# A change to a kernel

A Trainium2 kernel in raw Bass. Each change is traced through the code before it is run; then its result is given, and at the end why.

## The inputs

From the reference program:

~~~python
D_MODEL = 1024
BATCH = 1
SEQ = 512
DEPTH = 2
CHUNK = 64
RMS_EPS = 1e-6
S5_WIDTH = 512
S5_GROUP_CH = 16
S5_GROUPS = S5_WIDTH // S5_GROUP_CH
S5_STATE = 64
ML_HEADS = 4
ML_HEAD_DIM = 128
ML_WIDTH = ML_HEADS * ML_HEAD_DIM
ML_CONV = 4
AB_IN = S5_WIDTH + 3 * ML_WIDTH
AB_OUT = S5_WIDTH + ML_WIDTH
SWA_Q_HEADS = 16
SWA_KV_HEADS = 2
SWA_GROUP = SWA_Q_HEADS // SWA_KV_HEADS
SWA_HEAD_DIM = 64
SWA_WINDOW = 128
SWA_WIN_CHUNKS = SWA_WINDOW // CHUNK
SWA_QKV = (SWA_Q_HEADS + 2 * SWA_KV_HEADS) * SWA_HEAD_DIM
N_REL_BUCKETS = 32
REL_MAX_DIST = 128
D_FF = 2816
FFN_CONV = 3
N_EVEN = (DEPTH + 1) // 2
N_ODD = DEPTH // 2
kernel_name = 'hybrid_s5_mlstm_swa_convffn'
~~~

## The kernel

This version passes the check below. Parts that the changes do not touch are left out, as marked.

~~~python
from contextlib import ExitStack
import numpy as np
import concourse.bass as bass
from concourse import mybir
P = 128
SEQ = 512
DM = 1024
KB = DM // P
D_FF = 2816
FJ = D_FF // P
HEADS = 4
SB = SEQ // P
GROUPS, GCH, STATE = 32, 16, 64
PAIRS = GROUPS // 2
CH = P // GCH
NCH = SEQ // CH
SUP = 8
QH, AHD, WIN = 16, 64, 64
# ... lines 19 to 24 left out
T_IN, T_QK = 0, 12
T_O = 13
# ... lines 27 to 37 left out
O_IN, O_O, O_GLU, O_OUT = 0, 12, 16, 20
O_UP = [28, 98]
O_DN = [O_UP[0] + 2 * FJ, O_UP[1] + 2 * FJ]
O_QKV = O_DN[0] + KB
O_WO = O_QKV + NQKV
assert O_WO + KB == O_UP[1]
# ... lines 44 to 49 stand in the diff
for _n, _w in (("g_mix0", KB), ("g_ffn0", KB), ("g_mix1", KB), ("g_ffn1", KB), ("g_fin", KB),
               ("fw0", 4 * FJ), ("fw1", 4 * FJ), ("mlw", 4 * HEADS), ("mlb", HEADS), ("mlg", HEADS),
               ("bqkv", NQKV), ("sink", QH // 2), ("bgate", 1), ("ddiag", GROUPS),
# ... lines 53 to 65 left out
class Steps:
    def __init__(self, sem):
        self.sem, self.n, self.i, self.per = sem, 0, None, 0
    def up(self, ins):
        ins.then_inc(self.sem, 1)
        self.n += 1
# ... lines 72 to 78 left out
def build(nc, wstream, xT, params, bc, consts, band, outT, u_scratch):
# ... lines 80 to 82 left out
    def sem(name):
        return ctx.enter_context(nc.semaphore(name))
    top = [nc.sbuf_base + (-nc.sbuf_base) % 64]
    def at(name, shape, offset, dt=f32):
        return nc.alloc_sbuf_tensor_at(name, shape, dt, offset=offset)
    def size(shape):
        return (int(np.prod(shape[1:])) * 4 + 63) // 64 * 64
    def sb(name, shape, dt=f32):
# ... lines 91 to 101 left out
    ones = sb("ones", [P, P])
# ... lines 103 to 105 left out
    ssum_at = top[0]
# ... lines 107 to 109 left out
    def col(name, j=0, parts=P):
        o = COLS[name][0] + j
        return prm[0:parts, o:o + 1]
    def cols(name, parts=P):
        o, n = COLS[name]
        return prm[0:parts, o:o + n]
    base = top[0]
    end = nc.sbuf_usable_end
    def plan(*items, start=base):
        o, out = start, []
        for name, shape, dt in items:
            out.append(at(name, shape, o, dt))
            o += size(shape)
        assert o <= end, (items[0][0], o - end)
        return out
# ... lines 125 to 130 left out
    F2 = [P, PAIRS, P]
    F4 = [P, 2, PAIRS, P]
    (ff, gg, qT, kT, uc, uperm, xchi, xclo, sigo, xs, ksb) = plan(
# ... lines 134 to 140 stand in the diff
    xc_at = v_at + 8192
    sigo_at = xc_at + 2 * 8192
    toep = at("toep", [P, CH, GROUPS, GCH], gg_at)
# ... lines 144 to 149 left out
    ysb = at("ysb", [P, 2, CH, 8, GCH], m1_at + 8192)
    vT = at("vT", [P, HEADS, SEQ], v_at)
    hsq = at("hsq", [P, SEQ], v_at)
# ... lines 153 to 159 stand in the diff
    hb = at("hb", [P, 2, SEQ], xc_at + 8192 + 4096)
# ... lines 161 to 181 stand in the diff
        ("aq", [P, 8, SEQ], f32), ("akd", [P, 2, WIN + SEQ], f32), ("avT", [P, WIN + SEQ], f32),
        ("vwin", [P, NC, P], f32), ("bandsb", [P, 8, P], f32), ("sbuf2", [P, 2, 4, KW], f32),
# ... lines 184 to 187 left out
    bank = [ctx.enter_context(nc.psum_tensor(f"bank{b}", [P, SEQ], f32)) for b in range(8)]
# ... lines 189 to 193 left out
    out_freed = sem("out_freed")
    params_in, con_in, bc_in, band_in = sem("params_in"), sem("con_in"), sem("bc_in"), sem("band_in")
# ... lines 196 to 199 left out
    mean_done, rstd_done, rms_done = sem("mean_done"), sem("rstd_done"), sem("rms_done")
    xhi_done, xlo_done = sem("xhi_done"), sem("xlo_done")
    dve_step, act_step, pool_step = sem("dve_step"), sem("act_step"), sem("pool_step")
    conv_done, silu_done, a_done, ahi_done, alo_done = (sem(n) for n in (
        "conv_done", "silu_done", "a_done", "ahi_done", "alo_done"))
    u_saved, u_back = sem("u_saved"), sem("u_back")
    s5_recip, prep_done = sem("s5_recip"), sem("prep_done")
# ... lines 207 to 210 left out
    dt_done, g_built, lam_sq = sem("dt_done"), sem("g_built"), sem("lam_sq")
    k_ready, k_copied, k_final, toep_clear, toep_built = (sem(n) for n in (
        "k_ready", "k_copied", "k_final", "toep_clear", "toep_built"))
    m1_ready, m1_copied = sem("m1_ready"), sem("m1_copied")
    s5in_ready, s5in_copied, scan_done = sem("s5in_ready"), sem("s5in_copied"), sem("scan_done")
    qk_ready, gates_ready, gates_copied, fsel_ready = (sem(n) for n in (
        "qk_ready", "gates_ready", "gates_copied", "fsel_ready"))
    absf_done, expf_done, lnf_done, rows_done, sum_rows, emrow_done = (sem(n) for n in (
        "absf_done", "expf_done", "lnf_done", "rows_done", "sum_rows", "emrow_done"))
    acol_ready, acol_copied, vtok_ready, vtok_copied = (sem(n) for n in (
        "acol_ready", "acol_copied", "vtok_ready", "vtok_copied"))
    nmb_ready, emb_ready, e_done, sc_ready, w_done, w_used = (sem(n) for n in (
# ... lines 223 to 229 left out
    x_back, cdiag_set = sem("x_back"), sem("cdiag_set")
    g0_done, g_mid, q_done, q_evac, k_evac, f_done = (sem(n) for n in (
# ... lines 232 to 238 stand in the diff
        "asc_ready", "asc_read", "asc_done", "aexp_done", "anorm_done", "apt_ready", "apt_copied", "ao_ready"))
    asum_inv = sem("asum_inv")
# ... lines 241 to 247 left out
    def wait_tile_used(eng, t):
        if isinstance(t, tuple):
            eng.wait_ge(tile_used, t[1] * t[2] + used_count(t[0]))
        elif t == T_QK:
            eng.wait_ge(qk_ready, 8)
        elif t in (T_GLU, T_GLU + 1):
            eng.wait_ge(glu_ready, 2 * (t - T_GLU + 1))
        else:
            eng.wait_ge(tile_used, used_count(t))
    @block.sync
    def _(sp):
# ... lines 259 to 278 left out
        def load(t, s, need):
            sp.wait_ge(lo_done, need)
            sp.dma_start(raw[:, s, :], wstream[t]).then_inc(raw_in[s], 16)
        def loads(t0, t1):
            with sp.Fori(t0 // 2, t1 // 2) as r:
                need0, need1 = sp.snap(r * 2 - 1), sp.snap(r * 2)
                sp.wait_ge(lo_done, need0)
                sp.dma_start(raw[:, 0, :], pairs_of[r, 0]).then_inc(raw_in[0], 16)
                sp.wait_ge(lo_done, need1)
                sp.dma_start(raw[:, 1, :], pairs_of[r, 1]).then_inc(raw_in[1], 16)
        sp.dma_start(bcp[:, :, :], bc).then_inc(bc_in, 16)
        for t in range(4, 9):
            load(t, t % RAWS, t - 1)
        sp.wait_ge(out_freed, 4)
        sp.dma_start(u_scratch.rearrange("m p s c -> p m (s c)"), uperm[:, :, :]).then_inc(u_saved, 16)
# ... lines 294 to 305 stand in the diff
        for t in range(CH):
            sp.dma_start(toep[(CH - 1 - t) * GCH:P, t, :, :],
                         ksb[0:(t + 1) * GCH, :, :]).then_inc(toep_built, 16)
        load(21, 1, 20)
        sp.wait_ge(yb_done, HEADS)
        sp.wait_ge(galo_done, 4)
        sp.dma_start(h[:, :, :], xT).then_inc(x_back, 16)
# ... lines 313 to 329 left out
    def _(pool):
        steps = Steps(pool_step)
        G = nc.gpsimd
        def do(ins):
            steps.up(ins)
        def settle():
            pool.wait_ge(pool_step, steps.value())
# ... lines 337 to 345 left out
        def add_square(n, m):
            pool.wait_ge(sq_done, n + 1)
            if m == 0:
                pool.wait_ge(mean_done, n // KB)
                G.tensor_copy(ssum[:, :], sq[:, m % 2, :]).then_inc(acc_done, 1)
            else:
# ... lines 352 to 360 stand in the diff
            if s2 is None:
# ... lines 362 to 392 stand in the diff
        ts(PP[:, 0, :], W[:, 0, :], 1.0 / 720, ALU.mult, 1.0 / 120, ALU.add)
        ts(PP[:, 1, :], W[:, 1, :], 1.0 / 720, ALU.mult)
# ... lines 395 to 403 left out
        for k in range(EXPM_LOG + 1):
# ... lines 405 to 407 left out
            if k < EXPM_LOG:
                ts(C[:, 0, :], M[:, 0, :], 2.0, ALU.add)
                tt(Uu, M, both(M[:, 1, :]), ALU.mult)
# ... lines 411 to 424 stand in the diff
        BB = bcp[:, 0:2, :].rearrange("p r (a b) -> p r a b", b=GCH)
        def wide(ap):
            return ap.unsqueeze(1).unsqueeze(3).to_broadcast([P, 2, PAIRS, GCH])
        def g_step(s, src, br, bi, last=None):
            tt(T5, src, wide(br), ALU.mult)
            tt(U5, src, wide(bi), ALU.mult)
            settle()
            tt(gg[:, 0, :, s * GCH:(s + 1) * GCH], T5[:, 0], U5[:, 1], ALU.subtract)
            ins = G.tensor_tensor(gg[:, 1, :, s * GCH:(s + 1) * GCH], T5[:, 1], U5[:, 0], ALU.add)
            steps.up(ins) if last is None else ins.then_inc(last, 1)
            if last is None:
                settle()
# ... lines 437 to 443 stand in the diff
        for n in (1, 2, 4):
            q_re, q_im = (qq[:, r, n - 1, :].unsqueeze(1).unsqueeze(1).to_broadcast([P, 2, n, PAIRS])
# ... lines 446 to 451 left out
            ins.then_inc(q_done, 1) if n == 4 else steps.up(ins)
# ... lines 453 to 456 left out
        for s in range(4, CH):
# ... lines 458 to 481 stand in the diff
        last = slice((CH - 1) * GCH, CH * GCH)
        tt(ff[:, 0, :, last], T5[:, 0], U5[:, 1], ALU.add)
# ... lines 484 to 519 stand in the diff
            p4 = pbuf[:, w % 4, :, 0:KW - 1]
# ... lines 521 to 527 left out
    def _(act):
        steps = Steps(act_step)
        A = nc.scalar.activation
        def split_hi(t, i=0, per=0):
            act.wait_ge(raw_in[t % RAWS], i * (8 * per) + 16 * (t // RAWS + 1))
            if t >= RING:
                wait_tile_used(act, (t - RING, i, per) if per else t - RING)
            A(whi[:, t % RING, :], raw[:, t % RAWS, :], ACT.Copy).then_inc(hi_done, 1)
        def square(src, n, slot, i=0, per=0):
# ... lines 537 to 563 left out
        for k in range(KB):
            act.wait_ge(x_in[k], 16)
            A(xhi[:, k, :], xin[:, k, :], ACT.Copy, scale=col("g_mix0", k)).then_inc(xhi_done, 1)
            t, part = k // 2, slice(512 * (k % 2), 512 * (k % 2) + 512)
            act.wait_ge(raw_in[t % RAWS] if k % 2 else half_in[t], 16 * (t // RAWS + 1) if k % 2 else 16)
            A(whi[:, t, part], raw[:, t % RAWS, part], ACT.Copy).then_inc(hi_done if k % 2 else half_hi, 1)
            if k == 0:
                act.wait_ge(params_in, 16)
                A(sm[:, 39, :], cols("ldt"), ACT.Exp).then_inc(dt_done, 1)
        for m in range(KB):
# ... lines 574 to 580 stand in the diff
                act.wait_ge(mconv_done, m + 1)
                if m:
                    act.wait_ge(xclo_done, m)
                A(xcf[:, :], bank[7][:, :], ACT.Silu).then_inc(xcf_done, 1)
                act.wait_ge(xcf_done, m + 1)
                A(xchi[:, m, :], xcf[:, :], ACT.Copy).then_inc(xchi_done, 1)
        act.wait_ge(c_negated, 1)
        act.wait_ge(pads_set, 1)
        for f in range(2):
# ... lines 590 to 629 stand in the diff
        def decay(hd, s):
# ... lines 631 to 637 stand in the diff
                act.wait_ge(hms_ready, hd)
# ... lines 639 to 641 left out
            A(dsq[:, hd % 2, :], bank[NUM_BANK[hd] + 1][:, :], ACT.Square, scale=DEN_SCALE ** 0.5).then_inc(dsq_done, 1)
        def head_factor(hd):
            act.wait_ge(hms_added, hd + 1)
            steps.up(A(dsq[:, hd % 2, :], dsq[:, hd % 2, :], ACT.Ln, scale=float(DM // P)))
            act.wait_ge(act_step, steps.value())
# ... lines 647 to 671 left out
        for hd in range(HEADS):
# ... lines 673 to 794 left out
    def _(dve):
        steps = Steps(dve_step)
        V = nc.vector
        def settle():
            dve.wait_ge(dve_step, steps.value())
        def split_lo(t, i=0, per=0):
            dve.wait_ge(hi_done, i * per + (t + 1))
            V.tensor_tensor(wlo[:, t % RING, :], raw[:, t % RAWS, :], whi[:, t % RING, :].bitcast(f32),
                            ALU.subtract).then_inc(lo_done, 1)
# ... lines 804 to 809 left out
        for k in range(KB):
# ... lines 811 to 817 left out
            V.tensor_tensor(wlo[:, t, part], raw[:, t % RAWS, part], whi[:, t, part].bitcast(f32),
                            ALU.subtract).then_inc(lo_done if k % 2 else half_lo, 1)
        dve.wait_ge(params_in, 16)
        for m in range(KB):
            dve.wait_ge(sq_done, m + 1)
            if m:
                dve.wait_ge(acc_done, m)
                V.tensor_tensor(ssum[:, :], ssum[:, :], sq[:, m % 2, :], ALU.add).then_inc(acc_done, 1)
            else:
                V.tensor_copy(ssum[:, :], sq[:, 0, :]).then_inc(acc_done, 1)
# ... lines 828 to 834 stand in the diff
        def wide(ap):
            return ap.unsqueeze(1).unsqueeze(3).to_broadcast([P, 2, PAIRS, GCH])
        t5, u5 = gtmp, bank[5][:, :].rearrange("p (r j i) -> p r j i", r=2, i=GCH)
        qp = bank[4][:, 0:2 * SUP * PAIRS].rearrange("p (r k j) -> p r k j", r=2, j=PAIRS)
        def g_step(s):
            steps.up(V.tensor_tensor(t5[:, :, :, :], gg[:, :, :, 0:GCH], wide(qp[:, 0, s - 1, :]), ALU.mult))
            steps.up(V.tensor_tensor(u5, gg[:, :, :, 0:GCH], wide(qp[:, 1, s - 1, :]), ALU.mult))
            settle()
            part = slice(s * GCH, (s + 1) * GCH)
            steps.up(V.tensor_tensor(gg[:, 0, :, part], t5[:, 0], u5[:, 1], ALU.subtract))
            V.tensor_tensor(gg[:, 1, :, part], t5[:, 1], u5[:, 0], ALU.add).then_inc(g_mid, 1)
# ... lines 846 to 851 stand in the diff
            settle()
            part = slice(s * GCH, (s + 1) * GCH)
            steps.up(V.tensor_tensor(ff[:, 0, :, part], rtmp[:, 0, 0], rtmp[:, 1, 1], ALU.add))
            V.tensor_tensor(ff[:, 1, :, part], rtmp[:, 0, 1], rtmp[:, 1, 0], ALU.subtract).then_inc(f_done, 1)
            settle()
            dve.wait_ge(f_done, s + 1)
# ... lines 858 to 871 stand in the diff
            m = t % 4
            if t < 4:
                V.tensor_tensor(uperm[:, m, :].rearrange("p (s c) -> p c s", s=CH),
                                src[:, :].rearrange("p (c s) -> p c s", s=CH),
                                rstd[:, :].rearrange("p (c s) -> p c s", s=CH), ALU.mult).then_inc(out_freed, 1)
            elif t < 8:
# ... lines 878 to 888 left out
                for w in (2, 1, 0):
# ... lines 890 to 892 left out
                    if w:
                        steps.up(ins)
                ins.then_inc(mconv_done, 1)
# ... lines 896 to 942 stand in the diff
        V.tensor_copy(acol[:, :, :], bank[4][:, 0:SB * HEADS].rearrange("p (s h) -> p s h", h=HEADS)
# ... lines 944 to 946 left out
        V.tensor_tensor(ksb[0:GCH, :, :], ksb[0:GCH, :, :], skip, ALU.add).then_inc(k_final, 1)
        dve.wait_ge(k_final, 1)
        out_gate(2)
# ... lines 950 to 963 stand in the diff
            dve.wait_ge(sigo_done, hd + 1)
            V.scalar_tensor_tensor(out=hb[:, hd % 2, :], in0=bank[NUM_BANK[hd]][:, :], scalar=col("mlg", hd),
# ... lines 966 to 970 left out
        def head_sum(hd):
            dve.wait_ge(hms_ready, hd + 1)
            dve.wait_ge(floor_done, hd + 1)
            V.tensor_tensor(dsq[:, hd % 2, :], dsq[:, hd % 2, :], bank[3][:, :], ALU.add).then_inc(hms_added, 1)
# ... lines 975 to 978 left out
        def head_lo(hd):
# ... lines 980 to 987 stand in the diff
                weights(SB * hd + 1)
                head_gate(hd - 1)
            weights(SB * hd + 2)
            if hd == 0:
                split_lo(T_O + 3 + RING)
            if hd >= 2:
# ... lines 994 to 1023 stand in the diff
        head_sum(HEADS - 1)
        head_scale(HEADS - 1)
        head_lo(HEADS - 1)
        for m in range(4):
            dve.wait_ge(gahi_done, m + 1)
            V.tensor_tensor(xlo[:, m, :], ga[:, m, :], xhi[:, m, :].bitcast(f32),
                            ALU.subtract).then_inc(galo_done, 1)
# ... lines 1031 to 1220 left out
    def _(pe):
        MM = nc.tensor.matmul
# ... lines 1223 to 1227 left out
        def product(t, o, i=0, per=0, fresh=None, frees=False):
            pe.wait_ge(lo_done, i * per + (t + 1))
            if o >= 4:
                pe.wait_ge(out_freed, i * per + (o - 3))
            for b in range(KB):
                if fresh is not None:
                    pe.wait_ge(fresh[0], fresh[1] + b + 1)
                ins = block3(bank[o % 4][:, :], t % RING, b, xhi[:, b, :], xlo[:, b, :], b == 0, b == KB - 1)
                if frees and b < KB - 1:
                    ins.then_inc(x_free, 1)
            ins.then_inc(tile_used, 1)
# ... lines 1239 to 1241 left out
        def transpose(dst, src, k):
            return nc.tensor.transpose(dst, src, ident[0:k, 0:k])
        pe.wait_ge(consts_set, 1)
        for _ in range(12):
# ... lines 1246 to 1255 left out
        def project(t, o):
            pe.wait_ge(lo_done, t + 1)
            need = max([k + 1 for k in range(o) if IN_BANK[k] == IN_BANK[o]] + [0])
            if need:
                pe.wait_ge(out_freed, need)
            for b in range(KB):
                ins = block3(bank[IN_BANK[o]][:, :], t % RING, b, xhi[:, b, :], xlo[:, b, :],
                             b == 0, b == KB - 1)
            ins.then_inc(tile_used, 1)
# ... lines 1265 to 1268 left out
        for b in range(8):
# ... lines 1270 to 1273 left out
                pe.wait_ge(q_evac, hd + 1)
            block3(bank[QK_BANK[hd]][:, :], T_QK % RING, b, xchi[:, hd, :], xclo[:, hd, :], True,
# ... lines 1276 to 1301 stand in the diff
            for g in range(GROUPS):
                p0, j = STATE * (g % 2), g // 2
# ... lines 1304 to 1335 stand in the diff
        ins.then_inc(acol_ready, 1)
        def broadcast_max(hd):
            if hd:
                pe.wait_ge(e_done, SB * hd)
# ... lines 1340 to 1357 left out
        def s5_output(q):
# ... lines 1359 to 1364 left out
            for j in range(4 * q, 4 * q + 4):
                for r in range(2):
                    for f in range(2):
                        half = slice(STATE * f, STATE * f + STATE)
# ... lines 1369 to 1371 left out
        def s5_transposes(half):
            pe.wait_ge(y_copied, 2 * half + 2)
            for k in range(2):
                if half:
                    pe.wait_ge(gelu_done, k + 1)
                for t in range(4 * k, 4 * k + 4):
                    src = ysb[:, half, t, :, :].rearrange("p j i -> p (j i)")
# ... lines 1379 to 1388 left out
        for hd in range(HEADS):
            for s in range(SB):
# ... lines 1391 to 1399 left out
                MM(bank[NUM_BANK[hd] + 1][:, P * s:], ones[:, :], w, start=s == 0, stop=s == SB - 1).then_inc(w_used, 1)
# ... lines 1401 to 1406 left out
                if s == 2 and hd:
# ... lines 1408 to 1415 stand in the diff
        pe.wait_ge(dsq_done, HEADS - 1)
# ... lines 1417 to 1619 left out
    stream.insert(T_QK, np.concatenate(blocks, axis=1))
# ... lines 1621 to 1623 left out
    half = 4 * P
# ... lines 1625 to 1629 left out
        up = _tiles(a["ffn_w_up"][l])
# ... lines 1631 to 1689 left out
    u_scratch = nc.dram_tensor("u_scratch", (4, P, CH, NCH), dt, kind="Internal").ap()
# ... lines 1691 to 1694 left out
~~~

## The check

Each version is built for the chip and then run in the instruction-level simulator with its race detector on. The run must end, and the outputs must be finite and agree with the reference within bounds. A version can fail by a data race, a semaphore race, a deadlock, NaN or inf, wrong values, a read of memory that it has not written, or a refusal by the build. The simulator fills memory that was never written with NaN and refuses most reads of bytes that still belong to an earlier tile.

## Change 1, to the kernel above

~~~diff
--- before.py
+++ after.py
@@ -44,6 +44,8 @@
 RAWS, RING = 2, 4
 IN_BANK = (0, 1, 2, 3, 4, 5, 6, 0, 1, 2, 3, 0, 1, 2, 3, 0)
 QK_BANK = (1, 2, 3, 0)
+E_WIDTH = tuple(SEQ - P * s for s in range(SB))
+E_AT = tuple(sum(E_WIDTH[:s]) for s in range(SB))
 COLS = {}
 def _col(name, n):
     COLS[name] = (sum(w for _, w in COLS.values()), n)
@@ -134,7 +136,7 @@
         ("ff", F4, f32), ("gg", F4, f32), ("qT", [P, HEADS, SEQ], f32), ("kT", [P, HEADS, SEQ], f32),
         ("uc", [P, GROUPS, NCH], f32), ("uperm", [P, 4, SEQ], f32),
         ("xchi", [P, 4, SEQ], f32r), ("xclo", [P, 4, SEQ], f32r), ("sigo", [P, 4, SEQ], f32),
-        ("xs", [P, 2, PAIRS, NCH + 1], f32), ("ksb", [P, GROUPS, GCH], f32))
+        ("xs", [P, 2, PAIRS, NCH], f32), ("ksb", [P, GROUPS, GCH], f32))
     gg_at = base + size(F4)
     m1_at = base + 2 * size(F4)
     v_at = m1_at + 3 * 8192
@@ -153,7 +155,7 @@
     dsq = at("dsq", [P, 2, SEQ], v_at + 2048)
     vtok = at("vtok", [P, HEADS, SB, P], xc_at)
     yaf = at("yaf", [P, 4, SEQ], xc_at)
-    kt = at("kt", [P, SEQ], xc_at + 8192 + 2048)
+    kt = at("kt", [P, SEQ], gg_at + 12288)
     arow = at("arow", [HEADS, SEQ], xc_at + 8192 + 4096)
     fcum = at("fcum", [HEADS, SEQ], xc_at + 8192 + 6144)
     wbuf = at("wbuf", [P, 2, SEQ], xc_at + 8192)
@@ -161,21 +163,20 @@
     cdiag = at("cdiag", [P, 2, PAIRS, 2, GCH], sigo_at + 4096)
     nmrow = at("nmrow", [HEADS, SEQ], ssum_at - 4096)
     emrow = at("emrow", [32 + HEADS, SEQ], ssum_at - 2048)
-    qk2, aj2 = plan(("qk2", [P, 2 * PAIRS, SUP], f32), ("aj2", [P, 2 * PAIRS, SUP], f32), start=ssum_at)
-    tail = sigo_at + 8192 + size([P, 2, PAIRS, NCH + 1]) + 2048
-    bcp, xpad, cacc, xcf, ptmp, sm, qq, acol, ebuf = plan(
+    g8 = at("g8", [104, SEQ], ssum_at)
+    tail = sigo_at + 8192 + size([P, 2, PAIRS, NCH]) + 2048
+    bcp, xpad, cacc, xcf, ptmp, sm, qq, acol, turn = plan(
         ("bcp", [P, 4, PAIRS * GCH], f32), ("xpad", [P, 3 + SEQ], f32), ("cacc", [P, SEQ], f32),
         ("xcf", [P, SEQ], f32), ("ptmp", [P, 4, 256], f32), ("sm", [P, 40, PAIRS], f32),
         ("qq", [P, 2, SUP, PAIRS], f32), ("acol", [P, SB, HEADS], f32),
-        ("ebuf", [P, SB, SEQ], f32), start=tail)
+        ("turn", [P, 2, PAIRS, NCH], f32), start=tail)
     pt_at = tail + 4096 + 2112 + 2 * 2048
-    g8 = at("g8", [104, SEQ], pt_at + 4096 + 2560 + 1024 + 64)
+    ebuf = at("ebuf", [P, sum(E_WIDTH)], tail + 4096)
+    tprod = at("tprod", [P, 2, PAIRS // 2, NCH], gg_at)
+    uprod = at("uprod", [P, 2, PAIRS // 2, NCH], gg_at + 4096)
+    radius = at("radius", [P, PAIRS, NCH], gg_at + 8192)
     rtmp = at("rtmp", [P, 2, 2, PAIRS, GCH], tail + 4096 + 2112)
     lf = at("lf", [HEADS, SEQ], tail + 4096)
-    st1 = at("st1", [P, 2 * PAIRS, SUP], pt_at)
-    st2 = at("st2", [P, 2 * PAIRS, SUP], pt_at + 1024)
-    sv1 = at("sv1", [P, 2 * PAIRS, SUP], pt_at - 4096)
-    sv2 = at("sv2", [P, 2 * PAIRS, SUP], pt_at - 2048)
     fre, fim = ff[:, 0, :, :], ff[:, 1, :, :]
     gre, gim = gg[:, 0, :, :], gg[:, 1, :, :]
     (aq, akd, avT, vwin, bandsb, sbuf2, pbuf, ptb, ohi, olo, st) = plan(
@@ -232,7 +233,7 @@
         "g0_done", "g_mid", "q_done", "q_evac", "k_evac", "f_done"))
     kt_copied, kt_ready = sem("kt_copied"), sem("kt_ready")
     c_negated, f_last = sem("c_negated"), sem("f_last")
-    carry_done, sweep_done = sem("carry_done"), sem("sweep_done")
+    radius_set, turned, turned_scan = sem("radius_set"), sem("turned"), sem("turned_scan")
     kdup_in = sem("kdup_in")
     qkv_done, vwin_ready, vwin_copied = sem("qkv_done"), sem("vwin_ready"), sem("vwin_copied")
     asc_ready, asc_read, asc_done, aexp_done, anorm_done, apt_ready, apt_copied, ao_ready = (sem(n) for n in (
@@ -294,12 +295,16 @@
         load(9, 1, 8)
         load(10, 0, 9)
         sp.wait_ge(u_saved, 16)
+        def gather(s):
+            src = u_scratch.rearrange("m (g i) s c -> i (m g) s c", i=GCH)[:, :, CH - 1 - s, :]
+            sp.dma_start(uc[s * GCH:(s + 1) * GCH, :, :], src).then_inc(u_back, 16)
         for t in range(11, 15):
-            for s in (2 * (t - 11), 2 * (t - 11) + 1):
-                src = u_scratch.rearrange("m (g i) s c -> i (m g) s c", i=GCH)[:, :, CH - 1 - s, :]
-                sp.dma_start(uc[s * GCH:(s + 1) * GCH, :, :], src).then_inc(u_back, 16)
+            gather(t - 11)
             load(t, t % RAWS, t - 1)
-        for t in range(15, 21):
+        load(15, 1, 14)
+        for s in range(4, CH):
+            gather(s)
+        for t in range(16, 21):
             load(t, t % RAWS, t - 1)
         sp.wait_ge(k_final, 1)
         sp.wait_ge(toep_clear, 1)
@@ -352,9 +357,11 @@
                 pool.wait_ge(acc_done, n)
                 G.tensor_tensor(ssum[:, :], ssum[:, :], sq[:, m % 2, :], ALU.add).then_inc(acc_done, 1)
         pool.wait_ge(params_in, 16)
-        lr, den, dt = sm[:, 0, :], sm[:, 9, :], sm[:, 39, :]
+        lr, den, dt = sm[:, 0, :], sm[:, 26, :], sm[:, 39, :]
         li, ni = cols("aim"), sm[:, 1, :]
-        W, M, PP, Tt, Uu, C = (sm[:, 2 * k:2 * k + 2, :] for k in (1, 2, 3, 6, 7, 8))
+        W, M, PP, Tt, Uu, C = (sm[:, k:k + 4, :].rearrange("p (r k) j -> p r (k j)", r=2)
+                               for k in (2, 6, 10, 14, 18, 22))
+        pole, turning = slice(0, PAIRS), slice(PAIRS, 2 * PAIRS)
         def tt(o, a, b, op):
             do(G.tensor_tensor(o, a, b, op))
         def ts(o, a, s1, op0, s2=None, op1=ALU.bypass):
@@ -362,31 +369,24 @@
                 do(G.tensor_scalar(o, a, s1, None, op0))
             else:
                 do(G.tensor_scalar(o, a, s1, s2, op0, op1))
-        def cmul(orr, oi, ar, ai, br, bi, t):
-            tt(t[0], ar, br, ALU.mult)
-            tt(t[1], ai, bi, ALU.mult)
-            tt(t[2], ar, bi, ALU.mult)
-            tt(t[3], ai, br, ALU.mult)
-            settle()
-            tt(orr, t[0], t[1], ALU.subtract)
-            tt(oi, t[2], t[3], ALU.add)
-            settle()
         def both(ap):
-            return ap.unsqueeze(1).to_broadcast([P, 2, PAIRS])
-        def product(a, b0, b1):
-            tt(Tt, a, both(b0), ALU.mult)
-            tt(Uu, a, both(b1), ALU.mult)
+            return ap.unsqueeze(1).to_broadcast([P, 2] + list(ap.shape)[1:])
+        def product(a, b0, b1, t=Tt, u=Uu):
+            tt(t, a, both(b0), ALU.mult)
+            tt(u, a, both(b1), ALU.mult)
             settle()
         ts(lr, cols("are"), -1e-4, ALU.min)
         ts(ni, li, -1.0, ALU.mult)
-        tt(Tt[:, 1, :], li, li, ALU.mult)
-        settle()
-        tt(Tt[:, 0, :], lr, lr, ALU.mult)
-        settle()
-        G.tensor_tensor(den, Tt[:, 0, :], Tt[:, 1, :], ALU.add).then_inc(lam_sq, 1)
+        tt(Tt[:, 1, pole], li, li, ALU.mult)
+        settle()
+        tt(Tt[:, 0, pole], lr, lr, ALU.mult)
+        settle()
+        G.tensor_tensor(den, Tt[:, 0, pole], Tt[:, 1, pole], ALU.add).then_inc(lam_sq, 1)
         pool.wait_ge(dt_done, 1)
-        tt(W[:, 0, :], lr, dt, ALU.mult)
-        tt(W[:, 1, :], li, dt, ALU.mult)
+        tt(W[:, 0, pole], lr, dt, ALU.mult)
+        tt(W[:, 1, pole], li, dt, ALU.mult)
+        tt(W[:, 1, turning], li, dt, ALU.mult)
+        do(G.memset(W[:, 0, turning], 0.0))
         settle()
         ts(W, W, 2.0 ** -EXPM_LOG, ALU.mult)
         settle()
@@ -411,14 +411,15 @@
                 settle()
                 tt(Tt, M, both(C[:, 0, :]), ALU.mult)
                 settle()
-        ts(qq[:, 0, 0, :], M[:, 0, :], 1.0, ALU.add)
-        ts(qq[:, 1, 0, :], M[:, 1, :], 1.0, ALU.mult)
-        product(M, lr, ni)
-        tt(C[:, 0, :], Tt[:, 0, :], Uu[:, 1, :], ALU.subtract)
-        tt(C[:, 1, :], Tt[:, 1, :], Uu[:, 0, :], ALU.add)
+        ts(qq[:, 0, 0, :], M[:, 0, pole], 1.0, ALU.add)
+        ts(qq[:, 1, 0, :], M[:, 1, pole], 1.0, ALU.mult)
+        Tp, Up, Cp, Pp = (x[:, :, pole] for x in (Tt, Uu, C, PP))
+        product(M[:, :, pole], lr, ni, Tp, Up)
+        tt(Cp[:, 0, :], Tp[:, 0, :], Up[:, 1, :], ALU.subtract)
+        tt(Cp[:, 1, :], Tp[:, 1, :], Up[:, 0, :], ALU.add)
         pool.wait_ge(s5_recip, 1)
         settle()
-        tt(PP, C, both(den), ALU.mult)
+        tt(Pp, Cp, both(den), ALU.mult)
         settle()
         T5 = ptmp[:, 0:2, :].rearrange("p r (a b) -> p r a b", b=GCH)
         U5 = ptmp[:, 2:4, :].rearrange("p r (a b) -> p r a b", b=GCH)
@@ -437,7 +438,7 @@
         pool.wait_ge(bc_in, 16)
         neg = bcp[:, 3, :]
         G.tensor_scalar(neg, neg, -1.0, None, ALU.mult).then_inc(c_negated, 1)
-        g_step(0, BB, PP[:, 0, :], PP[:, 1, :], g0_done)
+        g_step(0, BB, Pp[:, 0, :], Pp[:, 1, :], g0_done)
         Tq, Uq = (ptmp[:, k:k + 2, 0:4 * PAIRS].rearrange("p r (a b) -> p r a b", b=PAIRS) for k in (0, 2))
         pool.wait_ge(g0_done, 1)
         settle()
@@ -458,24 +459,60 @@
             g_step(s, gg[:, :, :, 0:GCH], qq[:, 0, s - 1, :], qq[:, 1, s - 1, :], g_built)
             pool.wait_ge(g_built, s - 3)
             settle()
-        pool.wait_ge(mean_done, 1)
-        r2 = qk2[:, :, :].rearrange("p (r j) k -> p r j k", r=2)
-        i2 = aj2[:, :, :].rearrange("p (r j) k -> p r j k", r=2)
-        Ts = [ptmp[:, j, 0:4 * PAIRS].rearrange("p (b a) -> p b a", b=PAIRS) for j in range(4)]
-        ts(r2[:, 0, :, 0], qq[:, 0, 7, :], 1.0, ALU.mult)
-        ts(i2[:, 1, :, 0], qq[:, 1, 7, :], 1.0, ALU.mult)
-        settle()
-        for n in (1, 2, 4):
-            bb = [x.to_broadcast([P, PAIRS, n]) for x in (r2[:, 0, :, n - 1:n], i2[:, 1, :, n - 1:n])]
-            cmul(r2[:, 0, :, n:2 * n], i2[:, 1, :, n:2 * n], r2[:, 0, :, 0:n], i2[:, 1, :, 0:n],
-                 bb[0], bb[1], [t[:, :, 0:n] for t in Ts])
-        ts(r2[:, 1, :, :], r2[:, 0, :, :], 1.0, ALU.mult)
-        G.tensor_scalar(i2[:, 0, :, :], i2[:, 1, :, :], -1.0, None, ALU.mult).then_inc(prep_done, 1)
-        pool.wait_ge(prep_done, 1)
-        settle()
+        Z, Tz, Uz = M[:, :, turning], Tt[:, :, turning], Uu[:, :, turning]
+        ts(Z[:, 0, :], Z[:, 0, :], 1.0, ALU.add)
+        settle()
+        for _ in range(3):
+            product(Z, Z[:, 0, :], Z[:, 1, :], Tz, Uz)
+            tt(Z[:, 0, :], Tz[:, 0, :], Uz[:, 1, :], ALU.subtract)
+            tt(Z[:, 1, :], Tz[:, 1, :], Uz[:, 0, :], ALU.add)
+            settle()
+        tt(Tz, Z, Z, ALU.mult)
+        settle()
+        tt(Uz[:, 0, :], Tz[:, 0, :], Tz[:, 1, :], ALU.add)
+        settle()
+        ts(Uz[:, 0, :], Uz[:, 0, :], -0.5, ALU.mult, 1.5, ALU.add)
+        settle()
+        tt(turn[:, :, :, 0], Z, both(Uz[:, 0, :]), ALU.mult)
+        settle()
+        tt(Tz, turn[:, :, :, 0], qq[:, :, CH - 1, :], ALU.mult)
+        settle()
+        tt(C[:, 0, turning], Tz[:, 0, :], Tz[:, 1, :], ALU.add)
+        n = 1
+        while n < NCH:
+            m = min(n, GCH)
+            Tn, Un = (ptmp[:, k:k + 2, 0:m * PAIRS].rearrange("p r (a b) -> p r a b", b=m) for k in (0, 2))
+            t_re, t_im = (turn[:, r:r + 1, :, n - 1:n].to_broadcast([P, 2, PAIRS, m]) for r in range(2))
+            for o in range(0, n, m):
+                tt(Tn, turn[:, :, :, o:o + m], t_re, ALU.mult)
+                tt(Un, turn[:, :, :, o:o + m], t_im, ALU.mult)
+                settle()
+                tt(turn[:, 0, :, n + o:n + o + m], Tn[:, 0], Un[:, 1], ALU.subtract)
+                tt(turn[:, 1, :, n + o:n + o + m], Tn[:, 1], Un[:, 0], ALU.add)
+                settle()
+            n *= 2
+        pool.wait_ge(k_ready, 1)
+        ts(radius[:, :, :], C[:, 0, turning].unsqueeze(2).to_broadcast([P, PAIRS, NCH]), 1.0, ALU.mult)
+        settle()
+        G.memset(radius[:, :, 0:1], 0.0).then_inc(radius_set, 1)
+        def turned_by(hf, back):
+            js = slice(PAIRS // 2 * hf, PAIRS // 2 * (hf + 1))
+            x = xs[:, :, js, :]
+            tt(tprod[:, :, :, :], x, turn[:, 0:1, js, :].to_broadcast([P, 2, PAIRS // 2, NCH]), ALU.mult)
+            tt(uprod[:, :, :, :], x, turn[:, 1:2, js, :].to_broadcast([P, 2, PAIRS // 2, NCH]), ALU.mult)
+            settle()
+            tt(x[:, 0], tprod[:, 0], uprod[:, 1], ALU.add if back else ALU.subtract)
+            ins = G.tensor_tensor(x[:, 1], tprod[:, 1], uprod[:, 0], ALU.subtract if back else ALU.add)
+            return ins
+        pool.wait_ge(s5in_copied, 2)
+        for hf in range(2):
+            turned_by(hf, True).then_inc(turned, 1)
+            pool.wait_ge(turned, hf + 1)
+            settle()
         CC = bcp[:, 2:4, :].rearrange("p r (a b) -> p r a b", b=GCH)
         tt(T5, CC, wide(qq[:, 0, CH - 1, :]), ALU.mult)
         tt(U5, CC, wide(qq[:, 1, CH - 1, :]), ALU.mult)
+        pool.wait_ge(mean_done, 1)
         pool.wait_ge(c_negated, 1)
         pool.wait_ge(g_mid, 3)
         settle()
@@ -484,36 +521,13 @@
         G.tensor_tensor(ff[:, 1, :, last], T5[:, 1], U5[:, 0], ALU.subtract).then_inc(f_last, 1)
         pool.wait_ge(f_last, 1)
         settle()
-        pool.wait_ge(s5in_copied, 2)
-        X = [xs[:, r, :, 1:NCH + 1].rearrange("p j (s i) -> p j s i", i=SUP) for r in range(2)]
-        XX = xs[:, :, :, 1:NCH + 1].rearrange("p r j (s i) -> p (r j) s i", i=SUP)
-        def axpy(dst, co, prev, a, b, shape):
-            tt(a, co[0].to_broadcast(shape), prev[0], ALU.mult)
-            half = [shape[0], PAIRS] + list(shape[2:])
-            tt(b[:, 0:PAIRS], co[1][:, 0:PAIRS].to_broadcast(half), prev[1][1], ALU.mult)
-            tt(b[:, PAIRS:], co[1][:, PAIRS:].to_broadcast(half), prev[1][0], ALU.mult)
+        for hf in range(2):
+            pool.wait_ge(turned_scan, 2 * hf + 2)
+            turned_by(hf, False).then_inc(scan_done, 1)
+            pool.wait_ge(scan_done, hf + 1)
             settle()
-            tt(a, a, b, ALU.add)
-            settle()
-            tt(dst, dst, a, ALU.add)
-            settle()
-        a8, b8 = st1[:, :, 0:SUP], st2[:, :, 0:SUP]
-        for i in range(1, SUP):
-            axpy(XX[:, :, :, i], (qk2[:, :, 0:1], aj2[:, :, 0:1]),
-                 (XX[:, :, :, i - 1], (X[0][:, :, :, i - 1], X[1][:, :, :, i - 1])), a8, b8,
-                 [P, 2 * PAIRS, SUP])
-        a1, b1 = st1[:, :, 0:1], st2[:, :, 0:1]
-        for s in range(1, SUP):
-            axpy(XX[:, :, s, SUP - 1:SUP], (qk2[:, :, SUP - 1:SUP], aj2[:, :, SUP - 1:SUP]),
-                 (XX[:, :, s - 1, SUP - 1:SUP], (X[0][:, :, s - 1, SUP - 1:SUP], X[1][:, :, s - 1, SUP - 1:SUP])),
-                 a1, b1, [P, 2 * PAIRS, 1])
-        G.memset(xs[:, 0, :, 0:1], 0.0).then_inc(carry_done, 1)
-        a7, b7 = st1[:, :, 0:SUP - 1], st2[:, :, 0:SUP - 1]
-        for i in range(4):
-            axpy(XX[:, :, 1:, i], (qk2[:, :, i:i + 1], aj2[:, :, i:i + 1]),
-                 (XX[:, :, 0:SUP - 1, SUP - 1], (X[0][:, :, 0:SUP - 1, SUP - 1], X[1][:, :, 0:SUP - 1, SUP - 1])),
-                 a7, b7, [P, 2 * PAIRS, SUP - 1])
-        G.memset(xs[:, 0, :, 0:1], 0.0).then_inc(scan_done, 1)
+        pool.wait_ge(kt_ready, 1)
+        G.memset(toep[:, :, :, :], 0.0).then_inc(toep_clear, 1)
         sum_squares(1)
         sum_squares(2)
         for w in range(2 * NC):
@@ -574,7 +588,7 @@
             square(xin[:, m, :], m, m % 2)
         split_hi(RING)
         row_factor(0)
-        for t in range(1, 12):
+        for t in range(1, 10):
             split_hi(t + RING)
             if 5 <= t < 9:
                 m = t - 5
@@ -590,40 +604,40 @@
             r = slice(STATE * f, STATE * f + STATE)
             A(cdiag[r, :, :, f, :], bcp[r, 2:4, :].rearrange("p r (j i) -> p r j i", i=GCH),
               ACT.Copy).then_inc(cdiag_set, 1)
+        split_hi(T_QK + 2)
         for hd in range(HEADS):
             act.wait_ge(qk_ready, hd + 1)
             A(qT[:, hd, :], bank[QK_BANK[hd]][:, :], ACT.Copy).then_inc(q_evac, 1)
+        split_hi(T_QK + 3)
         for hd in range(HEADS):
             act.wait_ge(qk_ready, HEADS + hd + 1)
             A(kT[:, hd, :], bank[QK_BANK[hd]][:, :], ACT.Copy).then_inc(k_evac, 1)
         split_hi(T_QK + RING)
-        split_hi(T_O + RING)
         for b in range(8):
             act.wait_ge(m1_ready, b + 1)
             dst = (m1re if b < 4 else m1im)[:, 4 * (b % 4):4 * (b % 4) + 4, :]
             A(dst, bank[4 + b % 4][:, :].rearrange("p (j q) -> p j q", q=P), ACT.Copy).then_inc(m1_copied, 1)
-        act.wait_ge(s5in_ready, 2)
+        act.wait_ge(k_ready, 1)
+        A(kt[:, :], bank[3][:, :], ACT.Copy).then_inc(kt_copied, 1)
         for r in range(2):
+            act.wait_ge(s5in_ready, r + 1)
             for k in range(2):
-                ins = A(xs[:, r, 8 * k:8 * k + 8, 1:NCH + 1],
-                        bank[4 + 2 * r + k][:, :].rearrange("p (j c) -> p j c", c=NCH), ACT.Copy)
+                ins = A(xs[:, r, 8 * k:8 * k + 8, 1:NCH],
+                        bank[4 + 2 * r + k][:, :].rearrange("p (j c) -> p j c", c=NCH)[:, :, 0:NCH - 1], ACT.Copy)
             ins.then_inc(s5in_copied, 1)
         for hd in range(HEADS):
             act.wait_ge(vtok_ready, hd + 1)
-            A(vtok[:, hd, :, :], bank[5 + hd % 3][:, :].rearrange("p (s v) -> p s v", v=P),
+            A(vtok[:, hd, :, :], bank[4 + hd][:, :].rearrange("p (s v) -> p s v", v=P),
               ACT.Copy).then_inc(vtok_copied, 1)
         act.preload_act_table_set("natural_log_exp_and_others")
         act.wait_ge(fsel_ready, 1)
-        A(lf[:, :], bank[5][0:HEADS, :], ACT.Abs).then_inc(absf_done, 1)
+        A(lf[:, :], bank[1][0:HEADS, :], ACT.Abs).then_inc(absf_done, 1)
         act.wait_ge(absf_done, 1)
         A(lf[:, :], lf[:, :], ACT.Exp, scale=-1.0).then_inc(expf_done, 1)
         act.wait_ge(expf_done, 1)
         A(lf[:, :], lf[:, :], ACT.Ln, bias=1.0).then_inc(lnf_done, 1)
+        split_hi(T_O + RING)
         split_hi(T_O + 1 + RING)
-        act.wait_ge(k_ready, 1)
-        A(kt[:, :], bank[7][:, :], ACT.Copy).then_inc(kt_copied, 1)
-        A(toep[:, :, :, :].rearrange("p t g i -> p (t g i)"), ones[:, 0:1].to_broadcast([P, CH * GROUPS * GCH]),
-          ACT.Copy, scale=0.0).then_inc(toep_clear, 1)
         act.wait_ge(sum_rows, 1)
         A(emrow[32:32 + HEADS, :], fcum[:, :], ACT.Exp, scale=-2.0).then_inc(emrow_done, 1)
         split_hi(T_O + 2 + RING)
@@ -631,7 +645,7 @@
             act.wait_ge(nmb_ready, hd + 1)
             if hd:
                 act.wait_ge(w_done, SB * (hd - 1) + s + 1)
-            A(ebuf[:, s, P * s:], bank[2][:, P * s:], ACT.Exp, bias=acol[:, s, hd:hd + 1]).then_inc(e_done, 1)
+            A(ebuf[:, E_AT[s]:E_AT[s] + E_WIDTH[s]], bank[2][:, P * s:], ACT.Exp, bias=acol[:, s, hd:hd + 1]).then_inc(e_done, 1)
         def head_squares(hd):
             act.wait_ge(w_used, SB * (hd + 1))
             if hd:
@@ -828,7 +842,7 @@
         wait_tile_used(dve, 0)
         split_lo(RING)
         dve.wait_ge(lam_sq, 1)
-        V.reciprocal(sm[:, 9, :], sm[:, 9, :]).then_inc(s5_recip, 1)
+        V.reciprocal(sm[:, 26, :], sm[:, 26, :]).then_inc(s5_recip, 1)
         dve.wait_ge(rstd_done, 1)
         dve.wait_ge(pads_set, 1)
         dve.wait_ge(con_in, 16)
@@ -846,6 +860,14 @@
             settle()
             dve.wait_ge(g_mid, s)
         c2 = bcp[:, 2:4, :].rearrange("p r (j i) -> p r j i", i=GCH)
+        def turned_half(n):
+            hf, r = n // 2, n % 2
+            js = slice(PAIRS // 2 * hf, PAIRS // 2 * (hf + 1))
+            dve.wait_ge(radius_set, 1)
+            dve.wait_ge(turned, hf + 1)
+            x = xs[:, r, js, :].rearrange("p j c -> p (j c)")
+            V.tensor_tensor_scan(x, radius[:, js, :].rearrange("p j c -> p (j c)"), x, 0.0,
+                                 ALU.mult, ALU.add).then_inc(turned_scan, 1)
         def read_out(s):
             steps.up(V.tensor_tensor(rtmp[:, 0], c2, wide(qq[:, 0, s, :]), ALU.mult))
             steps.up(V.tensor_tensor(rtmp[:, 1], c2, wide(qq[:, 1, s, :]), ALU.mult))
@@ -858,14 +880,13 @@
         def out_gate(m):
             wait_tile_used(dve, T_O + m)
             V.tensor_tensor(sigo[:, m, :], bank[IN_BANK[O_O + m]][:, :], rstd[:, :], ALU.mult).then_inc(out_freed, 1)
-            if m < 3:
-                split_lo(T_O + m + RING)
         def conv_lo(m):
             dve.wait_ge(xchi_done, m + 1)
             V.tensor_tensor(xclo[:, m, :], xcf[:, :], xchi[:, m, :].bitcast(f32),
                             ALU.subtract).then_inc(xclo_done, 1)
         for t in range(12):
-            wait_tile_used(dve, max(t, 3))
+            if t < 11:
+                wait_tile_used(dve, max(t, 3))
             if 0 < t < 9:
                 split_lo(t + RING)
             src = bank[IN_BANK[t]]
@@ -896,47 +917,51 @@
             else:
                 if m == 0:
                     dve.wait_ge(u_saved, 16)
+                if m == 3:
+                    split_lo(T_QK + 1)
+                    split_lo(T_QK + 2)
+                    wait_tile_used(dve, t)
                 V.tensor_tensor(vT[:, m, :], src[:, :], rstd[:, :], ALU.mult).then_inc(out_freed, 1)
             if t == 8:
                 conv_lo(3)
         dve.wait_ge(g0_done, 1)
         dve.wait_ge(q_done, 1)
-        split_lo(T_QK + 1)
         dve.wait_ge(out_freed, 7)
         steps.up(V.tensor_copy(qp, qq[:, :, :, :]))
         settle()
         for step in range(1, 4):
             g_step(step)
-        dve.wait_ge(gates_ready, 1)
-        V.tensor_scalar(g8[:, :], bank[7][0:104, :], col("bgate", 0, 104), None, ALU.add).then_inc(gates_copied, 1)
-        split_lo(T_QK + 2)
         split_lo(T_QK + 3)
-        wait_tile_used(dve, T_QK)
         split_lo(T_QK + RING)
         out_gate(0)
-        for step in range(3):
+        read_out(0)
+        read_out(1)
+        dve.wait_ge(gates_ready, 1)
+        V.tensor_scalar(g8[:, :], bank[0][0:104, :], col("bgate", 0, 104), None, ALU.add).then_inc(gates_copied, 1)
+        for step in range(2, CH - 1):
             read_out(step)
-        read_out(3)
-        read_out(4)
         dve.wait_ge(lnf_done, 1)
-        steps.up(V.scalar_tensor_tensor(out=lf[:, :], in0=bank[5][0:HEADS, :], scalar=0.0, in1=lf[:, :],
+        steps.up(V.scalar_tensor_tensor(out=lf[:, :], in0=bank[1][0:HEADS, :], scalar=0.0, in1=lf[:, :],
                                         op0=ALU.min, op1=ALU.subtract))
         settle()
         steps.up(V.tensor_tensor_scan(fcum[:, :], ones[0:HEADS, 0:1].to_broadcast([HEADS, SEQ]), lf[:, :], 0.0,
                                       ALU.mult, ALU.add))
         settle()
         dve.wait_ge(fsel_ready, 2)
-        steps.up(V.tensor_tensor(arow[:, :], bank[4][0:HEADS, :], fcum[:, :], ALU.subtract))
+        steps.up(V.tensor_tensor(arow[:, :], bank[0][0:HEADS, :], fcum[:, :], ALU.subtract))
         settle()
         steps.up(V.tensor_tensor_scan(lf[:, :], arow[:, :], arow[:, :], 0.0, ALU.max, ALU.max))
         settle()
         V.tensor_scalar(nmrow[:, :], lf[:, :], -1.0, None, ALU.mult).then_inc(rows_done, 1)
         V.tensor_tensor(fcum[:, :], lf[:, :], fcum[:, :], ALU.add).then_inc(sum_rows, 1)
         out_gate(1)
-        read_out(5)
         skip = cacc[0:GCH, :].rearrange("p (g i) -> p g i", i=GCH)
         steps.up(V.tensor_tensor(skip, ident[0:GCH, 0:GCH].unsqueeze(1).to_broadcast([GCH, GROUPS, GCH]),
                                  cols("ddiag", GCH).unsqueeze(2).to_broadcast([GCH, GROUPS, GCH]), ALU.mult))
+        split_lo(T_O + RING)
+        turned_half(0)
+        turned_half(1)
+        split_lo(T_O + 1 + RING)
         dve.wait_ge(kt_ready, 1)
         V.tensor_copy(ksb[:, :, :], bank[6][:, :].rearrange("p (g i) -> p g i", i=GCH)).then_inc(k_copied, 1)
         dve.wait_ge(acol_ready, 1)
@@ -950,14 +975,14 @@
         def weights(k):
             hd, s = k // SB, k % SB
             dve.wait_ge(e_done, k + 1)
-            diag = ebuf[:, s, P * s:P * (s + 1)]
+            diag = ebuf[:, E_AT[s]:E_AT[s] + P]
             steps.up(V.scalar_tensor_tensor(out=diag, in0=diag, scalar=1.0, in1=tri, op0=ALU.min, op1=ALU.mult))
             settle()
             dve.wait_ge(sc_ready, k + 1)
             if k >= 2:
                 dve.wait_ge(w_used, k - 1)
             V.scalar_tensor_tensor(out=wbuf[:, k % 2, 0:SEQ - P * s], in0=bank[4 + k % 2][:, 0:SEQ - P * s],
-                                   scalar=float(P) ** -0.5, in1=ebuf[:, s, P * s:],
+                                   scalar=float(P) ** -0.5, in1=ebuf[:, E_AT[s]:E_AT[s] + E_WIDTH[s]],
                                    op0=ALU.mult, op1=ALU.mult).then_inc(w_done, 1)
         def head_gate(hd):
             dve.wait_ge(hsq_done, hd + 1)
@@ -980,8 +1005,11 @@
             dve.wait_ge(ybhi_done, hd + 1)
             V.tensor_tensor(xlo[:, 4 + hd, :], hb[:, hd % 2, :], xhi[:, 4 + hd, :].bitcast(f32),
                             ALU.subtract).then_inc(yb_done, 1)
+        split_lo(T_O + 2 + RING)
         weights(0)
+        turned_half(2)
         weights(1)
+        turned_half(3)
         out_gate(3)
         for hd in range(HEADS):
             if hd:
@@ -994,30 +1022,10 @@
                 head_scale(hd - 2)
                 head_lo(hd - 2)
             weights(SB * hd + 3)
-            if hd == 0:
-                read_out(6)
             if hd + 1 < HEADS:
                 weights(SB * (hd + 1))
             if hd:
                 head_sum(hd - 1)
-        X = [xs[:, r, :, 1:NCH + 1].rearrange("p j (s i) -> p j s i", i=SUP) for r in range(2)]
-        XX = xs[:, :, :, 1:NCH + 1].rearrange("p r j (s i) -> p (r j) s i", i=SUP)
-        n = SUP - 1
-        a7, b7 = sv1[:, :, 0:n], sv2[:, :, 0:n]
-        for i in range(4, n):
-            dve.wait_ge(carry_done, 1)
-            re, im = qk2[:, :, i:i + 1], aj2[:, :, i:i + 1]
-            steps.up(V.tensor_tensor(a7, re.to_broadcast([P, 2 * PAIRS, n]), XX[:, :, 0:n, SUP - 1], ALU.mult))
-            steps.up(V.tensor_tensor(b7[:, 0:PAIRS], im[:, 0:PAIRS].to_broadcast([P, PAIRS, n]),
-                                     X[1][:, :, 0:n, SUP - 1], ALU.mult))
-            steps.up(V.tensor_tensor(b7[:, PAIRS:], im[:, PAIRS:].to_broadcast([P, PAIRS, n]),
-                                     X[0][:, :, 0:n, SUP - 1], ALU.mult))
-            settle()
-            steps.up(V.tensor_tensor(a7, a7, b7, ALU.add))
-            settle()
-            V.tensor_tensor(XX[:, :, 1:, i], XX[:, :, 1:, i], a7, ALU.add).then_inc(sweep_done, 1)
-            if i < n - 1:
-                dve.wait_ge(sweep_done, i - 3)
         head_gate(HEADS - 1)
         head_scale(HEADS - 2)
         head_lo(HEADS - 2)
@@ -1276,26 +1284,36 @@
                    True).then_inc(qk_ready, 1)
         pe.wait_ge(k_evac, 1)
         project(T_O, O_O)
-        pe.wait_ge(k_evac, HEADS)
-        pe.wait_ge(rms_done, 1)
-        for k in range(12):
-            q = k % 4
-            ins = MM(bank[7][32 * q:32 * q + 8, :], cols("wg")[:, 8 * k:8 * k + 8],
-                     (qT, kT, vT)[k % 3][:, k // 3, :], start=k < 4, stop=k >= 8)
-        ins.then_inc(gates_ready, 1)
-        pe.wait_ge(con_in, 16)
-        pe.wait_ge(out_freed, 7)
-        pe.wait_ge(g_built, CH - 4)
-        pe.wait_ge(g_mid, 3)
-        for b in range(8):
-            if b == 3:
-                pe.wait_ge(gates_copied, 1)
+        def s5_in_turned(b):
             if b >= 4:
                 pe.wait_ge(m1_copied, b - 3)
             for k in range(4):
                 ins = transpose(bank[4 + b % 4][:, k * P:(k + 1) * P],
                                 (gre if b < 4 else gim)[:, 4 * (b % 4) + k, :], P)
             ins.then_inc(m1_ready, 1)
+        pe.wait_ge(con_in, 16)
+        pe.wait_ge(out_freed, 7)
+        pe.wait_ge(g_built, CH - 4)
+        pe.wait_ge(g_mid, 3)
+        for b in range(4):
+            s5_in_turned(b)
+        pe.wait_ge(k_evac, HEADS)
+        for k in range(12):
+            q = k % 4
+            ins = MM(bank[0][32 * q:32 * q + 8, :], cols("wg")[:, 8 * k:8 * k + 8],
+                     (qT, kT, vT)[k % 3][:, k // 3, :], start=k < 4, stop=k >= 8)
+        ins.then_inc(gates_ready, 1)
+        for b in range(4, 8):
+            s5_in_turned(b)
+        pe.wait_ge(cdiag_set, 2)
+        for jb in range(4):
+            for r, g in enumerate((gre, gim)):
+                for q in range(4):
+                    j = 4 * jb + q
+                    ins = MM(bank[3][32 * q:32 * q + 32, jb * P:(jb + 1) * P],
+                             cdiag[:, r, j, :, :].rearrange("p f i -> p (f i)"), g[:, j, :],
+                             start=jb == 0 and r == 0, stop=jb == 3 and r == 1)
+        ins.then_inc(k_ready, 1)
         pe.wait_ge(m1_copied, 8)
         pe.wait_ge(u_back, 16 * CH)
         for r, m1 in enumerate((m1re, m1im)):
@@ -1304,32 +1322,23 @@
                 ins = MM(bank[4 + 2 * r + j // 8][p0:p0 + STATE, (j % 8) * NCH:(j % 8 + 1) * NCH],
                          m1[:, j, p0:p0 + STATE], uc[:, g, :], start=True, stop=True)
             ins.then_inc(s5in_ready, 1)
-        pe.wait_ge(s5in_copied, 2)
         for hd in range(HEADS):
-            if hd == 3:
-                pe.wait_ge(vtok_copied, 1)
+            pe.wait_ge(s5in_copied, 1 + hd // 2)
             for s in range(SB):
-                ins = transpose(bank[5 + hd % 3][:, s * P:(s + 1) * P], vT[:, hd, s * P:(s + 1) * P], P)
+                ins = transpose(bank[4 + hd][:, s * P:(s + 1) * P], vT[:, hd, s * P:(s + 1) * P], P)
             ins.then_inc(vtok_ready, 1)
-        pe.wait_ge(vtok_copied, HEADS)
-        for half, dst in ((1, bank[5]), (0, bank[4])):
-            MM(dst[0:HEADS, :], cols("selg", 104)[:, 4 * half:4 * half + HEADS], g8[:, :],
+        pe.wait_ge(out_freed, O_O + 1)
+        pe.wait_ge(gates_copied, 1)
+        for half in (1, 0):
+            MM(bank[half][0:HEADS, :], cols("selg", 104)[:, 4 * half:4 * half + HEADS], g8[:, :],
                start=True, stop=True).then_inc(fsel_ready, 1)
         project(T_O + 1, O_O + 1)
-        pe.wait_ge(cdiag_set, 2)
-        for jb in range(4):
-            for r, g in enumerate((gre, gim)):
-                for q in range(4):
-                    j = 4 * jb + q
-                    ins = MM(bank[7][32 * q:32 * q + 32, jb * P:(jb + 1) * P],
-                             cdiag[:, r, j, :, :].rearrange("p f i -> p (f i)"), g[:, j, :],
-                             start=jb == 0 and r == 0, stop=jb == 3 and r == 1)
-        ins.then_inc(k_ready, 1)
-        project(T_O + 2, O_O + 2)
         pe.wait_ge(kt_copied, 1)
+        pe.wait_ge(vtok_copied, HEADS)
         for jb in range(4):
             ins = transpose(bank[6][:, jb * P:(jb + 1) * P], kt[:, jb * P:(jb + 1) * P], P)
         ins.then_inc(kt_ready, 1)
+        project(T_O + 2, O_O + 2)
         pe.wait_ge(rows_done, 1)
         for s in range(SB):
             ins = transpose(bank[4][:, s * HEADS:(s + 1) * HEADS], arow[:, s * P:(s + 1) * P], HEADS)
@@ -1408,8 +1417,7 @@
                     mean_square(hd - 1)
         broadcast_floor(HEADS - 1)
         pe.wait_ge(toep_built, 16 * CH)
-        pe.wait_ge(scan_done, 1)
-        pe.wait_ge(sweep_done, SUP - 5)
+        pe.wait_ge(scan_done, 2)
         pe.wait_ge(f_done, CH - 1)
         pe.wait_ge(f_last, 1)
         pe.wait_ge(num_gated, HEADS - 1)
~~~

### Trace

1. Hunks in order.
 - `E_WIDTH`, `E_AT`: widths 512, 384, 256, 128, offsets 0, 512, 896, 1152.
 - `xs` loses its 65th column.
 - `kt` moves to `gg_at + 12288`, and `g8` to `ssum_at`. `ebuf` is packed at `tail + 4096`, and `turn` takes its old place. `tprod`, `uprod` and `radius` lie in `gg`.
 - `radius_set`, `turned` and `turned_scan` replace `carry_done` and `sweep_done`.
 - SP: gathers are interleaved differently, and load 15 comes earlier.
 - Pool: the `sm` rows are widened to pole/turning pairs. A phase table, turn, turn-back and the `toep` memset are added.
 - ACT: splits are reordered, `kt` is copied from bank 3, 63 columns go to `xs`, and v-token copies come from banks 4 to 7.
 - DVE: reciprocal on row 26, scans in four parts, gates from bank 0, all `read_out` calls early.
 - PE: m1 transposes go around the gates, the k kernel goes to bank 3, fsel to banks 1 and 0.

2. `sm` rows: `sm[:, k:k + 4, :]` for k = 2, 6, 10, 14, 18, 22 ends at row 25. `den` is 26, `dt` is 39, and `lr`, `ni` are 0 and 1. No overlap. `(r k) j -> p r (k j)` gives [P,2,32], with pole at 0:16 and turning at 16:32. All four quarters of W are written before `ts(W, W, ...)`. `both` gives [P,2,32], or [P,2,16] for `Pp`. DVE's reciprocal uses row 26 too.

3. Phase arithmetic: `Z` becomes exp(i·li·dt), and three squarings give the eighth power. The factor 1.5 − 0.5|Z|² normalises it. `turn[..., 0]` dotted with `qq[:, :, 7, :]` is the eighth-power radius. Table trips: n=1 writes index 1 from 0 and 0. n=8 writes 8..15. n=32, m=16 writes 32..47 and 48..63, multiplying by index 31. Exponents (o+i+1)+n match index n+o+i. The temporaries need 16·16 = 256 elements, which is the `ptmp` width. Each trip settles before reuse.

4. Scan arithmetic: multiplying by the conjugate gives T0+U1 and T1−U0; the forward turn gives T0−U1 and T1+U0. `radius[:, :, 0:1]` is 0, so the flattened scan over 8·64 restarts at each pair. Column c therefore carries the state before chunk c, as the old columns 0..63 did.

5. Who writes `xs` column 0? ACT writes only `1:NCH`, and the removed memsets touched r=0 alone. The old output also needed r=1 column 0, so an initial fill must lie among the left-out lines, presumably under `pads_set`. The printed lines do not show its extent, which leaves a small residue.

6. Does DVE see `xs[:, 0]`, when `turned` rides on the write of `x[:, 1]`? The GPSIMD page of the Trainium skill says each core serves its own partitions and that completion joins all eight after the writes drain. The TensorE page calls each Q7 strictly FIFO. The part for `x[:, 0]` therefore precedes the increment. DVE waits `turned >= hf + 1`. Pool waits 2 and then 4 for `turned_scan`, which only DVE increments.

7. `gg` region: `tprod` 0..4095, `uprod` 4096..8191, `radius` 8192..12287, `kt` 12288..14335, of 16384. Pool writes after `k_ready`, and ACT writes `kt` after `k_ready`. PE raises it after both m1 transpose sets and all kernel matmuls. The `toep` memset follows `turned_scan` 4, `scan_done` 2 and `kt_ready`, so every reader is finished. SP still waits `toep_clear`.

8. Banks. QK banks are 1, 2, 3, 0. Gates enter bank 0 after `k_evac` 4; the whole bank was written by a full QK product, so the 104-row read meets no unwritten rows. Kernel k enters bank 3 after the same wait, and `project(T_O+2)` (bank 3) follows `kt_copied`. fsel into bank 1 waits `out_freed` 13, into bank 0 `gates_copied`. `rows_done` follows the DVE reads of both. v-token banks 4,5 need `s5in_copied` 1 and 6,7 need 2, as `1 + hd // 2` gives. Bank 6 for kt waits `vtok_copied` 4.
 The removed `rms_done` wait guarded bank 7. The transpose into bank 7 now follows `project(T_O)`'s `k_evac` 1, issued by ACT after its bank 7 Silu reads and `row_factor(0)`. `vT` is read by the gates after QK's use of bank 0, which needs the t=11 evacuation; that wait is in left-out lines.

9. Split and load chain. DVE does lo 5..12 in t=1..8, then 13 and 14 at t=11. ACT's hi 14 follows cdiag and needs only `c_negated` and load 14 (lo_done 13). Load 15 needs 14, load 16 needs 15, load 17 needs 16 and load 18 needs 17. Lo 15 and 16 follow the g_steps. Hi 16 waits `qk_ready` 8, which also protects lo 16's slot. Hi 17 follows Ln; lo 17 precedes the scans, load 19 needs 18 and load 20 needs 19. Hi 19 needs tile 15, projected after `kt_ready`, which needs nothing after DVE's first scans. No cycle appears.

10. `turned_half(0)` waits on Pool, which needs `k_ready` and `s5in_copied` 2. Both come from PE/ACT work before any DVE result of that point. `turned_half(2)` and `(3)` follow `weights(0)` and `(1)`; those need nothing of `toep` in the printed lines. PE waits `toep_built` only after the heads.

11. `g8` at `ssum_at`: 2048 bytes, as many as `qk2` plus `aj2` took. DVE has waited `rstd_done`, so the mean product has read `ssum`. Pool's next sum squares follow `kt_ready`, after PE's fsel reads. The `mean_done` wait still precedes Pool's `ff` write.

12. `ebuf`: 1280·4 = 5120 bytes from `tail+4096` to `tail+9216`. It covers `xpad`/`lf`, `cacc` and 960 bytes of `xcf`; `rtmp` overlaps as well. All `read_out` calls now precede `rows_done`. `lf` reads end before `sum_rows`, which ACT waits for. `skip` is `cacc[0:16]`, at `tail+6208`, and `ebuf` s=1 starts at `tail+6144`. DVE reads `skip` in `V.tensor_tensor(ksb..., skip, ...)`, after the `acol` copy. Can ACT's `decay(0, 1)` write earlier? It waits `nmb_ready` 1, and PE's waits ahead of `broadcast_max(0)` are left out. A wait for `out_freed` 15 (bank 3) would order it, since `out_gate(2)` follows `k_final`; a wait for only 14 would not. This stays open.

13. `turn` takes 8192 bytes, the same as the old `ebuf`, and `tail` falls by 128 bytes, so space does not grow. Packed slices in `decay` and `weights` match: `E_AT[s]` to `+E_WIDTH[s]`, diagonal the first 128. Reuse by the next head waits `w_done`.

14. Weighing: arithmetic, banks, ring order and the `gg` overlays close. The riskiest new access is ACT's `ebuf` write over `skip`, decided by unseen PE waits; a race there would be the first fault. The old `xs` fill is the second residue. For the riskiest shown overlay, the `toep` memset, `pool.wait_ge(kt_ready, 1)` closes it. The forecast is a pass, with the data race as the chief alternative.

Verdict before the run: it passes the check (chance of passing: 64 in 100).

### Result

The version failed with a data race.

~~~text
RaceCondition: Single-core race (core 0)
WRITE(ebuf_112) without proper synchronization with prior op READ(cacc_105) which is DVE instruction #128, but this WRITE is only synchronized with DVE instructions through #127.
Prior Instruction I-2110 : DVE TensorTensor wait:S[dve_step]>=48 out=[dt.float32@ksb_80_set:[[512, 16], [1, 512]]] in=[dt.float32@ksb_80_set:[[512, 16], [1, 512]], dt.float32@cacc_105_set:[[512, 16], [1, 512]]] op=AluOpType.add  update:S[k_final]++1
Current Instruction I-949 : ACT Activation wait:S[nmb_ready]>=1 out=[dt.float32@ebuf_112_set+512:[[1280, 128], [1, 384]]] in=[dt.float32@bank2_set+128:[[512, 128], [1, 384]], dt.float32@acol_110_set+4:[[16, 128], [1, 1]], 1, 0] func=ActivationFunctionType.Exp  update:S[e_done]++1
~~~

## Trying a fix

Step 12 left exactly this open. `ebuf_112_set+512` is `decay(0, 1)`, and `cacc_105` is `skip`, read by DVE instruction #128, which increments `k_final`. At this write ACT is synchronized only through #127. The packed `ebuf` placement needs a `k_final` wait before its first writes over `cacc`.

~~~diff
--- before.py
+++ after.py
@@ -646,4 +646,6 @@
             if hd:
                 act.wait_ge(w_done, SB * (hd - 1) + s + 1)
+            elif s:
+                act.wait_ge(k_final, 1)
             A(ebuf[:, E_AT[s]:E_AT[s] + E_WIDTH[s]], bank[2][:, P * s:], ACT.Exp, bias=acol[:, s, hd:hd + 1]).then_inc(e_done, 1)
         def head_squares(hd):
~~~

For head 0, blocks 1 to 3 now follow the last read of `skip`; block 0 ends at `tail + 6144`, below `cacc`. DVE raises `k_final` before `weights(0)`, and the ACT splits and copies it needs precede `decay`, so no cycle appears. The count of one is reached once and kept. Later heads wait for `w_done`. The remaining risk is a second fault, such as an unseen fill of `xs` or a left-out bank wait. Chance of passing: 82 in 100.

The patched version passed the check.

The run confirms that the `k_final` wait removes the reported race and that no second fault shows; the patched version was not run on a chip. The patch cures the fault by adding the missing order. It gives up the overlap of ACT's blocks 1 to 3 for head 0 with the DVE add, while block 0 stays free of this wait. The waits at s = 2 and 3 add no order if `decay` is called in rising s, and the run did not test them alone.

## Why change 1 failed

The deciding rule is that an overlapping write by another engine needs a wait that covers the earlier read. Before the change `ebuf` lay behind `acol` in `plan`, clear of `cacc`, so its writes needed no wait against the read of `skip`. The architecture page of the Trainium skill calls unsynchronised concurrent access a real hazard, so a chip has no ordering either: an overtaken read would corrupt the skip term on partitions 0 to 15. How often was not run.

The trace in hindsight. Step 12 found the exact pair and the exact bytes, then left it open with "This stays open", and step 14 forecast a pass. Step 12 kept alive an unseen wait for `out_freed` 15 and tied it to bank 3. The printed code speaks against that. `decay` reads `bank[2]`, and `IN_BANK[O_O + 1]` is 2, so freeing that bank needs only `out_gate(1)`, count 14. `out_gate(2)`, count 15, frees bank 3 and comes after `k_final`. In the failing version the only printed waits on `k_final` are on SP and DVE. The diff moves `ebuf` onto `cacc` and adds no wait to `decay` for the new alias, and the old layout gave no reason for one. That weighed towards a race.

Step 14 did name the `ebuf` write over `skip` the riskiest new access and a data race the chief alternative. Its false step was to forecast a pass all the same. The wait that it then cited, `pool.wait_ge(kt_ready, 1)`, concerns the `toep` memset and does nothing for this pair. Step 5's doubt about column 0 of `xs` touches lines that the patch leaves alone, and the patched version passed; the fill itself is still not printed. Step 9's "needs only" for hi 14 is too narrow: `split_hi(T_QK + 2)` also waits for the use of tile 10, and ACT waits for `pads_set` before it. That omission did not decide the result.

To carry over. When a buffer is moved onto scratch that another engine still reads, find the wait that orders the last such read before the first write of each slice. If the old layout had no overlap and the diff adds no wait, count an unclosed pair as a likely race.
